# A change to a kernel

A Trainium2 kernel in Tile. Each change is traced through the code before it is run; then its result is given, and at the end why.

## The inputs

From the reference program:

~~~python
D_MODEL = 1024
BATCH = 1
SEQ = 1024
DEPTH = 1
DEC_BATCH = 8
DEC_SEQ = 8
PAST_LEN = 8192
PAGE_SIZE = 128
N_HEADS_A = 4
HEAD_K = 128
HEAD_V = 128
QK_W = N_HEADS_A * HEAD_K
WIDTH_A = N_HEADS_A * HEAD_V
QKV_W = 2 * QK_W + WIDTH_A
CONV_W = 4
CHUNK = 64
POOL_WINDOWS = (2, 4, 8, 16)
N_POOL_GROUPS = 4
POOL_GROUP = 128
WIDTH_B = N_POOL_GROUPS * POOL_GROUP
POOL_HIST = 15
D_FF = 4 * D_MODEL
EPS = 1e-6
IN_SPLITS = (QK_W, QK_W, WIDTH_A, WIDTH_A, N_HEADS_A, N_HEADS_A, WIDTH_B, D_MODEL, D_MODEL)
IN_W = 2 * QK_W + 2 * WIDTH_A + 2 * N_HEADS_A + WIDTH_B + 2 * D_MODEL
kernel_name = 'hybrid_gdn_pool_decoder_step'
_drawn_inputs = setup_inputs
def setup_inputs(seed: int = 0) -> dict:
    key = jax.random.key(seed)
    ks = jax.random.split(key, 24)
    f32 = jnp.float32
    def nrm(k, shape, scale):
        return jax.random.normal(k, shape, f32) * scale
    dt = jnp.exp(jax.random.uniform(ks[8], (DEPTH, N_HEADS_A), f32, math.log(1e-3), math.log(1e-1)))
    return {
        'x_prompt': nrm(ks[0], (BATCH, SEQ, D_MODEL), 1.0),
        'x_sample': nrm(ks[1], (DEC_BATCH, DEC_SEQ, D_MODEL), 1.0),
        'state_conv': nrm(ks[2], (DEPTH, DEC_BATCH, CONV_W - 1, QKV_W), 1.0),
        'state_pool': nrm(ks[3], (DEPTH, DEC_BATCH, POOL_HIST, WIDTH_B), 1.0),
        'state_ssm': nrm(ks[4], (DEPTH, DEC_BATCH, N_HEADS_A, HEAD_K, HEAD_V), 0.5),
        'w_in': nrm(ks[5], (DEPTH, D_MODEL, IN_W), D_MODEL ** -0.5),
        'w_conv': nrm(ks[6], (DEPTH, CONV_W, QKV_W), CONV_W ** -0.5),
        'a_log': jnp.log(jax.random.uniform(ks[7], (DEPTH, N_HEADS_A), f32, 1.0, 16.0)),
        'dt_bias': dt + jnp.log(-jnp.expm1(-dt)),
        'w_onorm': 1.0 + nrm(ks[9], (DEPTH, HEAD_V), 0.02),
        'w_pool_mix': nrm(ks[10], (DEPTH, N_POOL_GROUPS, POOL_GROUP, POOL_GROUP), POOL_GROUP ** -0.5),
        'pool_scale': 1.0 + nrm(ks[11], (DEPTH, WIDTH_B), 0.02),
        'w_a_out': nrm(ks[12], (DEPTH, WIDTH_A, D_MODEL), WIDTH_A ** -0.5),
        'w_b_out': nrm(ks[13], (DEPTH, WIDTH_B, D_MODEL), WIDTH_B ** -0.5),
        'w_o': nrm(ks[14], (DEPTH, D_MODEL, D_MODEL), D_MODEL ** -0.5),
        'g_attn': 1.0 + nrm(ks[15], (DEPTH, D_MODEL), 0.02),
        'g_mlp': 1.0 + nrm(ks[16], (DEPTH, D_MODEL), 0.02),
        'w_up': nrm(ks[17], (DEPTH, D_MODEL, D_FF), D_MODEL ** -0.5),
        'w_down': nrm(ks[18], (DEPTH, D_FF, D_MODEL), D_FF ** -0.5),
        'g_final': 1.0 + nrm(ks[19], (D_MODEL,), 0.02),
    }
def setup_inputs(seed=0):
    import zlib
    import numpy as np
    out = dict(_drawn_inputs(seed))
    spreads = {}
    factors = {'w_onorm': 8.0, 'pool_scale': 6.136, 'g_mlp': 3.396, 'g_final': 2.846}
    for name, (base, spread) in spreads.items():
        noise = np.random.default_rng([zlib.crc32(name.encode()), seed]).standard_normal(out[name].shape)
        drawn = base * np.exp(spread * noise) if base else spread * noise
        out[name] = jnp.asarray(drawn.astype(out[name].dtype))
    for name, factor in factors.items():
        out[name] = (out[name] * factor).astype(out[name].dtype)
    return out
~~~

## The kernel

This version passes the check below. Parts that the changes do not touch are left out, as marked.

~~~python
# ... lines 1 to 4 stand in the diff
import concourse.tile as tile
from concourse import mybir
F32 = mybir.dt.float32
F32R = mybir.dt.float32r
BF16 = mybir.dt.bfloat16
I32 = mybir.dt.int32
AF = mybir.ActivationFunctionType
ALU = mybir.AluOpType
PSUM = bass.MemoryType.PSUM
DRAM = bass.MemoryType.DRAM
P = 128
D = 1024
KD = D // P
NT = 1088
# ... lines 19 to 23 left out
EPS = 1e-6
WINS = (2, 4, 8, 16)
HIST = 15
CT, CB = 544, 272
G, ORDER = 8, (0, 3, 2, 1, 4, 5, 6)
# ... lines 29 to 34 left out
C_CNT = 1160
C_W = 1186
C_ID = C_W
def constants():
# ... lines 39 to 53 left out
    at = C_CNT
    for w in WINS:
        c[:, at:at + w - 1] = 1.0 / np.arange(1, w, dtype=np.float32)[None, :]
        at += w - 1
    return c
class Builder:
# ... lines 60 to 62 left out
    def name(self, s):
        self.n += 1
        return f"{s}_{self.n}"
    def tr(self, out, in_, k=P):
        self.nc.tensor.transpose(out=out, in_=in_, identity=self.ident[0:k, 0:k])
    def rsqrt(self, x, cols):
        v = self.nc.vector
        y = self.sm.tile([P, cols], F32, name=self.name("rs"), tag=f"rs{cols}", bufs=4)
        t = self.sm.tile([P, cols], F32, name=self.name("rt"), tag=f"rt{cols}", bufs=2)
        v.tensor_scalar(out=y.bitcast(I32), in0=x.bitcast(I32), scalar1=-0.5, scalar2=MAGIC,
                        op0=ALU.mult, op1=ALU.add)
        for _ in range(3):
            v.tensor_mul(t, y, y)
            v.scalar_tensor_tensor(out=t, in0=t, scalar=-0.5, in1=x, op0=ALU.mult, op1=ALU.mult)
            v.scalar_tensor_tensor(out=y, in0=t, scalar=1.5, in1=y, op0=ALU.add, op1=ALU.mult)
        return y
    def rsqrt1(self, y, s, scale, eps):
        v = self.nc.vector
        x, z, t = (self.sm.tile([P, 1], F32, name=self.name("r1"), tag=f"r1{i}", bufs=3)[0:s.shape[0], :] for i in range(3))
        v.tensor_scalar(out=x, in0=s, scalar1=scale, scalar2=eps, op0=ALU.mult, op1=ALU.add)
        v.tensor_scalar(out=y.bitcast(I32), in0=x.bitcast(I32), scalar1=-0.5, scalar2=MAGIC,
                        op0=ALU.mult, op1=ALU.add)
        v.tensor_scalar(out=z, in0=x, scalar1=-0.5, scalar2=None, op0=ALU.mult)
        for _ in range(3):
            v.scalar_tensor_tensor(out=t, in0=y, scalar=z, in1=y, op0=ALU.mult, op1=ALU.mult)
            v.scalar_tensor_tensor(out=y, in0=t, scalar=1.5, in1=y, op0=ALU.add, op1=ALU.mult)
# ... lines 89 to 97 left out
    def weights(self, src, kb, hi=None, lo=None, raw=None, pool=None, early=False):
# ... lines 99 to 101 left out
        if pool:
            hi, lo = self.big(F32R), self.big(F32R)
        elif hi is None:
            hi, lo = self.wtile("wh"), self.wtile("wl")
        hi, lo = hi[:, 0:D], lo[:, 0:D]
# ... lines 107 to 112 left out
    def wtile(self, tag):
# ... lines 114 to 116 left out
        return self.wp.tile([P, D], F32R, name=self.name(tag), tag=tag, bufs=2)
    def mm3(self, ps, wh, wl, xh, xl, first, last):
        mm = self.nc.tensor.matmul
        mm(ps, lhsT=wh, rhs=xh, start=first, stop=False)
        mm(ps, lhsT=wh, rhs=xl, start=False, stop=False)
        mm(ps, lhsT=wl, rhs=xh, start=False, stop=last)
# ... lines 123 to 130 left out
        ps = self.psmm()
# ... lines 132 to 139 left out
    def drain(self, steps):
        while True:
            try:
                next(steps)
            except StopIteration as e:
                return e.value
    def pump(self, pe, side=0):
        for q, ns in ((self.side, side), (self.bulk, pe)):
# ... lines 148 to 155 left out
    def finish_until(self, q, name):
        while any(n == name for n, _ in q):
# ... lines 158 to 162 left out
    def build(self):
        tc, nc = self.tc, self.nc
        with ExitStack() as ctx, ExitStack() as ctx2:
            self.cp = ctx.enter_context(tc.tile_pool(name="cp", bufs=1))
            self.sm = ctx.enter_context(tc.tile_pool(name="sm", bufs=1))
            self.wp = ctx.enter_context(tc.tile_pool(name="wp", bufs=1))
            self.st = ctx.enter_context(tc.tile_pool(name="st", bufs=1))
            self.dp = ctx.enter_context(tc.tile_pool(name="dp", bufs=1, space=DRAM))
            ctxp = ctx.enter_context(ExitStack())
            self.pm = ctxp.enter_context(tc.tile_pool(name="pm", bufs=1, space=PSUM))
            ctxh = ctx.enter_context(ExitStack())
            self.cq = ctxh.enter_context(tc.tile_pool(name="cq", bufs=1))
            self.hp = ctxh.enter_context(tc.tile_pool(name="hp", bufs=1))
            self.xT_d = self.dp.tile([KD, P, NT], F32, name="xT_d")
            self.x1_d = self.dp.tile([KD, P, NT], F32, name="x1_d")
            self.F_d = self.dp.tile([16, 7, P, CT], F32, name="F_d")
            self.on_d = self.dp.tile([H, P, NT], F32, name="on_d")
            self.ta_d = self.dp.tile([KD, P, NT], F32, name="ta_d")
            self.tb_d = self.dp.tile([KD, P, NT], F32, name="tb_d")
            self.tz_d = self.dp.tile([H, P, NT], F32, name="tz_d")
# ... lines 183 to 187 left out
            self.bulk, self.side, self.due = deque(), deque(), {}
            rp = ctx2.enter_context(tc.tile_pool(name="rp", bufs=1, reuse_waits="tile"))
            self.rp = rp
            with tc.tile_pool(name="p0", bufs=1, reuse_waits="tile") as self.p0:
                self.start()
            with tc.tile_pool(name="g", bufs=1, reuse_waits="tile") as self.g:
                cuts = (0,) + (2, 5, 9, 18)
                for h in range(H):
                    self.bulk.extend(("gate", self.gate(*f)) for f in fills[cuts[h]:cuts[h + 1]])
                    if h < H - 1:
                        self.bulk.append((h + 1, self.head(h + 1)))
# ... lines 199 to 203 left out
                for h in range(H):
                    self.finish_until(self.bulk, h)
                    self.finish_until(self.side, (h, 1))
                    qkv = self.qkv
                    self.pump(500, 0)
                    prep = self.prepare(h, qkv)
                    self.chain(h, *qkv[0:2], prep)
                while self.bulk or self.side:
# ... lines 212 to 241 stand in the diff
        nc, a = self.nc, self.a
        warm = self.p0.tile([P, 1], F32, name="warm")
        nc.vector.memset(warm, 0.0)
        nc.scalar.activation(out=warm, in_=warm, func=AF.Exp)
        self.xt, raws = [], []
# ... lines 247 to 250 left out
        for t in range(NCH):
            rows = P if t < 8 else 64
            x = self.p0.tile([P, D], F32, name=self.name("x"), tag="x", bufs=9)
            src = a["x_prompt"][0, t * P:(t + 1) * P, :] if t < 8 else a["x_sample"].rearrange("b t d -> (b t) d")
            nc.sync.dma_start(out=x[0:rows, :], in_=src)
            self.xt.append(x)
            for i in {2: (0, 1, 2)}.get(t, ()):
                raw = self.p0.tile([P, D], F32, name=self.name("raw"), tag="raw", bufs=3)
                nc.sync.dma_start(out=raw.rearrange("p (k c) -> p k c", k=KD),
                                  in_=self.w_in(i * 512).rearrange("(k p) c -> p k c", p=P))
                raws.append(raw)
        ps = self.psch()
        self.tr(ps[:, 0:8], vec[0:8, :], 8)
# ... lines 264 to 266 left out
        self.ss = self.sm.tile([P, NCH], F32, name="ss1")
        extra = [self.wp.tile([P, D], F32R, name=f"w{i}", tag="wr", bufs=2) for i in range(2)]
        self.first = [self.weights(None, KD, raw=raws[0], early=True), self.weights(None, KD, raw=raws[1], early=True),
                      self.weights(None, KD, raw=raws[2], hi=extra[0], lo=extra[1], early=True)]
        self.stats = [self.stats1(0)]
        self.norm1(0)
        self.bulk.append((0, self.head0(0)))
        for tb in range(1, 3):
            self.norm1(tb)
            self.finish_until(self.bulk, 0)
            self.bulk.append((0, self.head0(tb)))
        self.setup()
        self.finish_until(self.bulk, 0)
    def setup(self):
# ... lines 281 to 283 left out
        vec = self.p0.tile([P, D], F32, name="vecb", tag="x", bufs=9)[:, 0:P]
# ... lines 285 to 288 left out
        ps = self.psch()
        self.tr(ps[:, 0:61], vec[0:61, :], 61)
# ... lines 291 to 299 left out
        sc = [self.p0.tile([P, D], F32, name=f"sc{i}", tag="x", bufs=9) for i in range(2)]
# ... lines 301 to 303 left out
        sp = self.p0.tile([P, D], F32, name="sp", tag="x", bufs=9)[:, 0:512]
        nc.sync.dma_start(out=sp[0:120, :], in_=a["state_pool"].rearrange("o b t c -> (o b t) c"))
        self.scT = self.cq.tile([P, 12, 24], F32, name="scT")
        ps = self.psch()
        for m in range(12):
            self.tr(ps[:, m * 24:(m + 1) * 24], sc[m // 6][0:24, m % 6 * P:(m % 6 + 1) * P], 24)
        nc.vector.tensor_copy(self.scT.rearrange("p m t -> p (m t)"), ps[:, 0:288])
        self.spT = self.cq.tile([P, 4, 120], F32, name="spT")
        ps = self.psch()
        for m in range(4):
            self.tr(ps[:, m * 120:(m + 1) * 120], sp[0:120, m * P:(m + 1) * P], 120)
# ... lines 315 to 323 left out
    def stats1(self, tb):
        nc, ss = self.nc, self.ss
        n = TBS[tb][1]
        tiles = self.tiles1(tb)
        rstd = self.sm.tile([P, 3], F32, name=self.name("rstd"), tag="rs3", bufs=4)
        for j, (t, rows) in enumerate(tiles):
            junk = self.p0.tile([P, D], BF16, name=self.name("junk"), tag="junk", bufs=1)
            nc.scalar.activation(out=junk[0:rows, :], in_=self.xt[t][0:rows, :], func=AF.Square,
                                 accum_out=ss[0:rows, t:t + 1])
            self.rsqrt1(rstd[0:rows, j:j + 1], ss[0:rows, t:t + 1], 1.0 / D, EPS)
        psr = self.psch()
        for j, (t, rows) in enumerate(tiles):
            self.tr(psr[:, j * P:j * P + rows], rstd[0:rows, j:j + 1].broadcast_to([rows, P]), rows)
        rbc = self.p0.tile([P, 384], F32, name=self.name("rbc"), tag="rbc", bufs=2)
        nc.scalar.copy(out=rbc[:, 0:n], in_=psr[:, 0:n])
        return rbc
    def norm1(self, tb):
        nc = self.nc
        t0, n = TBS[tb]
        tiles = self.tiles1(tb)
        hi = self.hp.tile([P, KD, n], F32R, name=self.name("hi"), tag=f"hi{tb}", bufs=1)
        lo = self.hp.tile([P, KD, n], F32R, name=self.name("lo"), tag=f"lo{tb}", bufs=1)
        self.act.append((hi, lo))
        rbc = self.stats[tb]
        for k in range(KD):
# ... lines 349 to 357 left out
            if k % 4 == 0:
                xs = self.p0.tile([P, 4, 384], F32, name=self.name("xs"), tag="xs", bufs=2)
# ... lines 360 to 369 left out
    def gates(self):
        nc, a, v = self.nc, self.a, self.nc.vector
        A = self.g.tile([P, 512], F32, name="ga_", tag="o", bufs=2)
        B = self.g.tile([P, 512], F32, name="gb_", tag="o", bufs=2)
# ... lines 374 to 378 left out
        nc.scalar.copy(out=w[:, :, 0:8], in_=raw)
# ... lines 380 to 388 left out
        ps = self.pstr()
        for c in range(NCH):
            rows = P if c < 8 else 64
# ... lines 392 to 429 left out
        ps = self.psch()
# ... lines 431 to 443 left out
        ps = self.psch()
# ... lines 445 to 451 left out
        ps = self.psch()
# ... lines 453 to 457 left out
    def projected(self, m, tag, w):
        R = self.rp.tile([P, 1115], F32, name=self.name("R"), tag=tag, bufs=2)
# ... lines 460 to 463 left out
    def keep(self, state, tb, ps):
        nc = self.nc
        _, R, Rs = state
# ... lines 467 to 533 left out
    def prepare(self, h, qkv):
# ... lines 535 to 538 left out
        rows = lambda t, w: t[0:P * 512].rearrange("(p c) -> p c", c=512)[:, 0:w]
# ... lines 540 to 573 left out
        for _ in zip(*grow):
            self.pump(600, 600)
        return out
    def gt(self, tag, nb, bufs=2):
# ... lines 578 to 583 left out
        ps = self.pstr()
# ... lines 585 to 589 left out
    def products(self, h, qT, kT, c0, nb):
# ... lines 591 to 597 left out
        sq = self.sm.tile([P, 2, nb], F32, name=self.name("sqk"), tag=f"sqk{nb}", bufs=2)
# ... lines 599 to 606 left out
        def squares(src, which):
# ... lines 608 to 610 left out
            for i in range(nb):
                junk = g.tile([P, P], BF16, name=self.name("jk"), tag="jk", bufs=1)
# ... lines 613 to 615 left out
        ps = squares(kT, 1)
# ... lines 617 to 640 left out
    def grow(self, N, T, U):
# ... lines 642 to 648 left out
        Z = self.gt("Z", nb)
        ps = self.pstr()
# ... lines 651 to 655 left out
        ps = self.pstr()
# ... lines 657 to 661 left out
        Z = self.gt("Z", nb)
        ps = self.pstr()
# ... lines 664 to 670 left out
        ps = self.pstr()
# ... lines 672 to 682 left out
        Z = self.gt("Z", nb)
        ps = self.pstr()
# ... lines 685 to 687 left out
        nc.scalar.copy(out=Z[64:P, 0:256], in_=ps[64:P, 0:256])
        yield
        ps = self.pstr()
# ... lines 691 to 695 left out
    def chain(self, h, qT, kT, prep):
# ... lines 697 to 701 left out
        S = None
        for r in prep[0:2]:
            c0, nb, kd, vs, qk, U, br2, rq = (r[k] for k in ("c0", "nb", "kd", "vs", "qk", "U", "br2", "rq"))
            o = g.tile([P, 512], F32, name=self.name("o"), tag="o", bufs=2)
            for i in range(nb):
# ... lines 707 to 734 left out
                S = Sn
# ... lines 736 to 746 left out
    def small(self, tag, bufs=2):
# ... lines 748 to 760 left out
        ps = self.pstr()
# ... lines 762 to 802 left out
    def normed(self, h, c0, nb, o, rq):
        nc, v, g = self.nc, self.nc.vector, self.g
        so = self.sm.tile([P, nb], F32, name=self.name("so"), tag=f"so{nb}", bufs=2)
        for i in range(nb):
            junk = g.tile([P, P], BF16, name=self.name("jo"), tag="jo", bufs=1)
# ... lines 808 to 817 left out
        ps = self.pstr()
# ... lines 819 to 848 left out
    def pool_branch(self):
# ... lines 850 to 861 left out
        for gi, win in reversed(list(enumerate(WINS))):
            cnt = C_CNT + sum(WINS[:gi]) - gi
            w = self.weights(self.w_in(2056 + gi * P), KD)
            A, B = self.big(), self.big()
# ... lines 866 to 876 left out
            nc.gpsimd.tensor_copy(pt[:, gi, 0:15], A[:, NP:NP + 15])
            nc.gpsimd.tensor_copy(pt[:, gi, 15:79].rearrange("p (b t) -> p b t", t=8), As[:, :, HIST:23])
            L = HIST + NP
            src, srcs, step = A, As, 1
            other, others = B, Bs
            Cc = self.big() if win > 2 else None
            Cs = self.mx.tile([P, 8, 23], F32, name=self.name("Cs"), tag="As", bufs=4) if win > 2 else None
            while step < win:
                lo = 2 * step - 1
                v.tensor_tensor(out=other[:, lo:L], in0=src[:, lo:L], in1=src[:, lo - step:L - step], op=ALU.add)
                v.tensor_tensor(out=others[:, :, lo:23], in0=srcs[:, :, lo:23], in1=srcs[:, :, lo - step:23 - step],
                                op=ALU.add)
                if src is A:
                    src, srcs, other, others = other, others, Cc, Cs
                else:
                    src, srcs, other, others = other, others, src, srcs
                step *= 2
            pl = self.big()
            v.scalar_tensor_tensor(out=pl[:, win - 1:NP], in0=src[:, HIST + win - 1:L], scalar=1.0 / win,
                                   in1=A[:, HIST + win - 1:L], op0=ALU.mult, op1=ALU.subtract)
            v.tensor_tensor(out=pl[:, 0:win - 1], in0=src[:, HIST:HIST + win - 1], in1=C[:, cnt:cnt + win - 1],
                            op=ALU.mult)
            v.tensor_tensor(out=pl[:, 0:win - 1], in0=pl[:, 0:win - 1], in1=A[:, HIST:HIST + win - 1],
                            op=ALU.subtract)
            v.scalar_tensor_tensor(out=pl[:, NP:NT].rearrange("p (b t) -> p b t", t=8), in0=srcs[:, :, HIST:23],
                                   scalar=1.0 / win, in1=As[:, :, HIST:23], op0=ALU.mult, op1=ALU.subtract)
            pend.append((ticks + 3, self.pool_mix(gi, wm, pl)))
# ... lines 904 to 906 left out
        for f in self.rest:
            for i, _ in enumerate(f):
# ... lines 909 to 912 left out
        t = self.big()
        ps = self.psch()
        for gi in range(4):
            self.tr(ps[0:79, gi * P:(gi + 1) * P], pt[:, gi, :])
# ... lines 917 to 920 left out
    def pool_mix(self, gi, wm, pl):
        nc, v = self.nc, self.nc.vector
        hi, lo = self.big(F32R), self.big(F32R)
        for tb, (t0, n) in enumerate(TBS):
            ps = self.psch()
            nc.tensor.matmul(ps[:, 0:n], lhsT=wm[:, gi * P:(gi + 1) * P], rhs=pl[:, t0:t0 + n], start=True, stop=True)
            nc.scalar.activation(out=hi[:, t0:t0 + n], in_=ps[:, 0:n], func=AF.Copy, scale=self.p_scale(gi))
            v.scalar_tensor_tensor(out=lo[:, t0:t0 + n], in0=ps[:, 0:n], scalar=self.p_scale(gi),
                                   in1=hi[:, t0:t0 + n].bitcast(F32), op0=ALU.mult, op1=ALU.subtract)
            if tb < 2:
                yield True
        self.ob[gi] = hi, lo
    def sub(self, tiles):
        return lambda k, tb: tuple(t[:, TBS[tb][0]:TBS[tb][0] + TBS[tb][1]] for t in tiles[k])
    def split(self, hi, lo, f, eng=None):
        self.nc.scalar.copy(out=hi, in_=f)
        (eng or self.nc.vector).tensor_tensor(out=lo, in0=f, in1=hi.bitcast(F32), op=ALU.subtract)
    def gate_z(self, h):
# ... lines 939 to 941 left out
        hi, lo = self.big(F32R), self.big(F32R)
        for tb, (t0, n) in enumerate(TBS):
            on, t = self.tmp(), self.tmp()
            nc.gpsimd.dma_start(out=on[:, 0:n], in_=self.on_d[h, :, t0:t0 + n])
            nc.gpsimd.dma_start(out=t[:, 0:n], in_=self.tz_d[h, :, t0:t0 + n])
            v.tensor_tensor(out=on[:, 0:n], in0=on[:, 0:n], in1=t[:, 0:n], op=ALU.mult)
            self.split(hi[:, t0:t0 + n], lo[:, t0:t0 + n], on[:, 0:n])
# ... lines 949 to 956 stand in the diff
                u = []
                for i, (x, d) in enumerate(((self.oa, self.ta_d), (self.ob, self.tb_d))):
                    wk = [t[:, 4 * i:4 * i + 4, :] for t in w]
                    t = self.tmp()
# ... lines 961 to 963 left out
                    u.append(t)
                v.tensor_tensor(out=u[0][:, 0:n], in0=u[0][:, 0:n], in1=u[1][:, 0:n], op=ALU.add)
                for c in range(2):
                    lo, hi = max(t0, c * CT), min(t0 + n, (c + 1) * CT)
                    if lo < hi:
# ... lines 969 to 974 stand in the diff
        self.npp = getattr(self, "npp", -1) + 1
        return self.pp(("b1", "b2", "b1", "b3")[self.npp % 4])
    def halves(self, t):
# ... lines 978 to 985 stand in the diff
        cols = slice(c * CT, (c + 1) * CT)
        for i in range(KD):
            kt, j = i // 2, i % 2
            m = kt + 4 * j
            w = self.weights(self.a["w_o"][0, :, m * P:(m + 1) * P], KD)
            x = self.tmp()
            nc.sync.dma_start(out=x, in_=self.xT_d[m, :, cols])
            ps = self.ppn()
            for b in range(2):
                for k in range(KD):
                    xh, xl = (t[:, k % 2, b * CB:(b + 1) * CB] for t in self.mg[c][k // 2])
                    self.mm3(ps[:, b, 0:CB], w[0][:, k, :], w[1][:, k, :], xh, xl, k == 0, k == KD - 1)
            if c == 1 and i in (1, 4):
                self.norm2(0, self.acc0, i == 4)
            v.scalar_tensor_tensor(out=self.halves(x), in0=ps[:, :, 0:CB], scalar=0.5, in1=self.halves(x),
                                   op0=ALU.mult, op1=ALU.add)
            nc.gpsimd.dma_start(out=self.x1_d[m, :, cols], in_=x)
            if j == 0:
                F = self.fp.tile([P, 7, CB], F32, name=self.name("F"), tag="F", bufs=1)
            nc.scalar.activation(out=F[:, 2 * j:2 * j + 2, :], in_=self.halves(x), func=AF.Copy, scale=self.g_mlp(m))
            if i == 0:
                nc.scalar.activation(out=acc, in_=x, func=AF.Square)
            else:
                t = self.tmp()
                nc.scalar.activation(out=t, in_=x, func=AF.Square)
                nc.gpsimd.tensor_tensor(out=acc, in0=acc, in1=t, op=ALU.add)
# ... lines 1012 to 1017 stand in the diff
                sub(4, 1, 0)
                sub(5, 3, 4)
                sub(1, 3, 1)
                sub(6, 2, 5)
                for q, s in enumerate((0, 2, 5, 4, 1, 3, 6)):
                    self.split(ops[q][0][:, kt, :], ops[q][1][:, kt, :], F[:, s, :])
        if c == 0:
            self.acc0 = acc
        else:
            self.acc1 = acc
    def norm2(self, c, acc, second):
        nc, v = self.nc, self.nc.vector
        cuts = [(b, j, min(P, CB - j * P)) for b in range(2) for j in range(3)]
        if not second:
            ss = self.sm.tile([P, 6], F32, name=self.name("ss2"), tag="ms6", bufs=2)
            v.memset(ss, 1.0)
            ps = self.ppn()[:, 0, :]
            for n, (b, j, rows) in enumerate(cuts):
                nc.tensor.matmul(ps[0:rows, n:n + 1], lhsT=acc[:, b * CB + j * P:b * CB + j * P + rows],
                                 rhs=self.one, start=True, stop=True)
            for n, (b, j, rows) in enumerate(cuts):
                v.tensor_scalar(out=ss[0:rows, n:n + 1], in0=ps[0:rows, n:n + 1], scalar1=1.0 / D, scalar2=EPS,
                                op0=ALU.mult, op1=ALU.add)
            self.rstd2 = self.rsqrt(ss, 6)
            return
        ps = self.ppn()
        for n, (b, j, rows) in enumerate(cuts):
            self.tr(ps[:, b, j * P:j * P + rows], self.rstd2[0:rows, n:n + 1].broadcast_to([rows, P]), rows)
        nc.scalar.copy(out=self.halves(self.rb[:, c * CT:(c + 1) * CT]), in_=ps[:, :, 0:CB])
    def a_raw(self, i):
        if not hasattr(self, "raws"):
            self.raws, self.aops, self.ss_ = {}, {}, {}
        if i < 16 and i not in self.raws:
            tag = ("wr", "wl")[i % 2]
            self.raws[i] = [self.wp.tile([P, 4, 256], F32, name=self.name("raw"), tag=tag, bufs=2) for _ in range(2)]
            for j, t in enumerate(self.raws[i]):
                self.nc.sync.dma_start(out=t, in_=self.a["w_up"][0, j * 512:(j + 1) * 512, i * 256:(i + 1) * 256]
                                       .rearrange("(k p) c -> p k c", p=P))
    def a_op(self, i, q):
        if i >= 16:
            return
        nc, v = self.nc, self.nc.vector
        half = lambda t, n: t[:, :, n * P:(n + 1) * P]
        r0, r1 = self.raws[i]
        a11, a21, a12, a22 = half(r0, 0), half(r0, 1), half(r1, 0), half(r1, 1)
        if q == 2:
            self.ss_[i] = self.fp.tile([P, 3, 512], F32, name=self.name("S"), tag="F", bufs=1)
        S = [self.ss_[i][:, n, :].rearrange("p (k c) -> p k c", k=4) for n in range(3)] if q >= 2 else None
        if q == 2:
            v.tensor_tensor(out=S[0], in0=a21, in1=a22, op=ALU.add)
            v.tensor_tensor(out=S[1], in0=S[0], in1=a11, op=ALU.subtract)
        elif q == 4:
            v.tensor_tensor(out=S[2], in0=a11, in1=a21, op=ALU.subtract)
# ... lines 1071 to 1077 stand in the diff
    def product(self, i, q, ps, c, first):
        ah, al = self.aops[i, q]
        bh, bl = self.B[c][q]
        mm, out = self.nc.tensor.matmul, ps[:, c, 0:CB]
        for k in range(4):
# ... lines 1083 to 1085 left out
    def up_pair(self, i, cs, side):
        nc, v = self.nc, self.nc.vector
        sl = slice(cs[0], cs[-1] + 1)
        at = lambda t: self.halves(t)[:, sl, :]
        b1, b2, b3 = (self.pp(t) for t in ("b1", "b2", "b3"))
        c1, c16, c5, c167, h21 = (None,) * 5
        def run(q, ps, first):
            for c in cs:
                self.product(i, q, ps, c, first)
        def copied(ps, t=None):
            t = self.tmp() if t is None else t
            nc.scalar.copy(out=at(t), in_=ps[:, sl, 0:CB])
            return t
        def done(src, t, row, n):
            rb = self.rb.rearrange("p (c n t) -> p n c t", c=2, n=2)[:, n, sl, :]
            v.scalar_tensor_tensor(out=at(t), in0=src, scalar=0.0, in1=rb, op0=ALU.max, op1=ALU.mult)
            nc.scalar.activation(out=at(t), in_=at(t), func=AF.Square)
            if (row, n) != (0, 1):
                keep(t, (0, 1, 5)[row + n])
        def keep(t, q):
            nc.sync.dma_start(out=self.F_d[i, q].rearrange("p (c t) -> p c t", c=2)[:, sl, :], in_=at(t))
        def less(o, a, b, q):
            nc.gpsimd.tensor_tensor(out=at(o), in0=at(a), in1=at(b), op=ALU.subtract)
            keep(o, q)
# ... lines 1110 to 1164 stand in the diff
        for g in range(G):
            order = [(0, 0), (0, 1), (1, 1), (1, 0)]
            for n, (c, pp) in enumerate(order if g % 2 == 0 else [(1 - c, pp) for c, pp in order]):
                if g and n == 0:
# ... lines 1169 to 1199 stand in the diff
            _, _, f, args = self.ev.pop(0)
# ... lines 1201 to 1209 stand in the diff
        for j in range(2):
            src = self.a["w_down"][0, g * 512:(g + 1) * 512, pp * 512:(pp + 1) * 512]
            self.nc.sync.dma_start(out=r[j].rearrange("p (k c) -> p k c", k=2),
                                   in_=src.rearrange("(k j p) c -> j p k c", j=2, p=P)[j])
        self.raws[g, pp, "d"] = [[t.rearrange("p (n i c) -> p i n c", i=2, c=P)[:, i] for t in r] for i in range(2)]
    def da_sum(self, g, pp, q):
        po = self.nc.gpsimd
        (a11, a12), (a21, a22) = self.raws[g, pp, "d"]
        if (g, pp) not in self.ss_:
            if (g, pp) == (0, 0):
                t = self.fp.tile([P, 3, 512], F32, name=self.name("S"), tag="F", bufs=1)
                S = [t[:, n, :] for n in (0, 1, 2, 1)]
            else:
                t, u = (self.wp.tile([P, D], F32, name=self.name("S"), tag="wh", bufs=2) for _ in range(2))
                S = [z[:, n * 512:(n + 1) * 512] for z in (t, u) for n in range(2)]
            self.ss_[g, pp] = [s.rearrange("p (n c) -> p n c", c=P) for s in S]
        S = self.ss_[g, pp]
        if q == 3:
            po.tensor_tensor(out=S[0], in0=a21, in1=a22, op=ALU.add)
        elif q == 2:
            po.tensor_tensor(out=S[1], in0=S[0], in1=a11, op=ALU.subtract)
        elif q == 4:
            po.tensor_tensor(out=S[2], in0=a11, in1=a21, op=ALU.subtract)
        elif q == 5:
            po.tensor_tensor(out=S[3], in0=a12, in1=S[1], op=ALU.subtract)
# ... lines 1235 to 1253 stand in the diff
        xv = lambda i, n: self.xs[pp, i, c][:, :, n * CB:(n + 1) * CB]
        def run(q, ps, first):
            for j, g in enumerate(gs):
                ah, al = self.aops[g, pp, q]
                bh, bl = (t.rearrange("p (k t) -> p k t", k=2) for t in self.bops[g, c, q])
                for p in range(2):
                    for k in range(2):
                        for n, (l, r) in enumerate(((ah, bh), (ah, bl), (al, bh))):
                            nc.tensor.matmul(ps[:, p, 0:CB], lhsT=l[:, k, p, :], rhs=r[:, k, :],
                                             start=first and j + k + n == 0,
                                             stop=j == len(gs) - 1 and k == 1 and n == 2, skip_group_check=not first)
        def copied(ps):
            t = self.halves(self.tmp())
            nc.scalar.copy(out=t, in_=ps[:, :, 0:CB])
# ... lines 1268 to 1297 stand in the diff
            def side():
                self.t += len(gs)
                self.events(self.t)
                if todo:
# ... lines 1302 to 1341 stand in the diff
            nc.sync.dma_start(out=self.o["y_prompt"][0, t0:t0 + n, :], in_=y[0:n, :])
        if n < rows:
            nc.sync.dma_start(out=self.o["y_sample"].rearrange("b t d -> (b t) d")[t0 + n - NP:t0 + rows - NP, :],
                              in_=y[n:rows, :])
_INS = ["x_prompt", "x_sample", "state_conv", "state_pool", "state_ssm", "w_in", "w_conv", "a_log", "dt_bias",
# ... lines 1347 to 1351 left out
def kernel(**inputs):
    import concourse.bacc as bacc
    from concourse.bass_utils import run_bass_kernel_spmd
# ... lines 1355 to 1363 left out
    return tuple(r.results[0][f"out_{n}_dram"] for n, _ in _OUTS)
~~~

## The check

Each version is built for the chip and then run in the instruction-level simulator with its race detector on. The run must end, and the outputs must be finite and agree with the reference within bounds. A version can fail by a data race, a semaphore race, a deadlock, NaN or inf, wrong values, a read of memory that it has not written, or a refusal by the build. The simulator fills memory that was never written with NaN and refuses most reads of bytes that still belong to an earlier tile. Tile gives a tile its slot at its first write; tiles of one tag take their slots in the order in which the code first writes them, while other ready work may be reordered; a deadlock over slots is found when the kernel is built. The race detector takes semaphore waits and drains, with what follows from them, as order. Queue order serves between TensorE's matmuls and transposes, except in the row-tile case below; on another engine it does not order a compute instruction's write after an earlier compute instruction's read, whatever the distance. It also counts as data races, when nothing orders them, two engines on one PSUM bank and 32-partition quadrant, reads included; two matmuls from different row tiles of one tiling mode into one bank and quadrant; and two Pool instructions in which different Q7 cores both read or both write the same 16 partitions, the cores being counted from each operand's start partition. A wait on an engine's compute instruction covers its earlier compute instructions. Most reads of SBUF or PSUM bytes last written under another tensor's name are refused, padding included.

## Change 1, to the kernel above

~~~diff
--- before.py
+++ after.py
@@ -1,4 +1,5 @@
 from collections import deque
+from heapq import heappop, heappush
 from contextlib import ExitStack
 import numpy as np
 import concourse.bass as bass
@@ -212,30 +213,31 @@
                     self.pump(1e4, 1e4)
                 self.rest = [self.gate(*f) for f in fills[cuts[H]:]]
             ctx2.close()
-            right = lambda nm: ctx.enter_context(tc.tile_pool(name=nm, bufs=1, side="right", reuse_waits="tile"))
-            self.X = right("X")
+            right = lambda nm, to: to.enter_context(tc.tile_pool(name=nm, bufs=1, side="right", reuse_waits="tile"))
+            ctxx = ExitStack()
+            self.X = right("X", ctxx)
             with tc.tile_pool(name="mx", bufs=1, side="right", reuse_waits="tile") as self.mx:
                 self.pool_branch()
                 ctxh.close()
-                self.Ya = ctx.enter_context(tc.tile_pool(name="Ya", bufs=1, reuse_waits="tile"))
-                self.Yb = ctx.enter_context(tc.tile_pool(name="Yb", bufs=1, reuse_waits="tile"))
+                self.Y = ctx.enter_context(tc.tile_pool(name="Y", bufs=1, reuse_waits="tile"))
                 self.outs()
             del self.mx
             ctxp.close()
+            ctxx.close()
+            self.X = right("Z", ctx)
+            self.places = ([(-300, ("Y", n)) for n in (16, 17)] + [(-290, ("X", n)) for n in range(18)]
+                           + [(-270 + n // 8, ("Y", n)) for n in range(16)])
             with tc.tile_pool(name="pu", bufs=1, space=PSUM, reuse_waits="tile") as self.pu:
-                self.fp = right("fp")
+                self.fp = right("fp", ctx)
                 self.rb = self.fp.tile([P, NT], F32, name="rb")
                 self.B = []
                 self.project(0)
                 self.project(1)
-                self.up_all()
-                self.down_all()
+                with tc.manual_schedule():
+                    self.up_all()
+                    self.down_all()
     def big(self, dt=F32):
         return self.X.tile([P, NT], dt, name=self.name("big"), tag="big", bufs=18)
-    def bigy(self, dt=F32, b=False):
-        if b:
-            return self.Yb.tile([P, NT], dt, name=self.name("bigyb"), tag="bigyb", bufs=8)
-        return self.Ya.tile([P, NT], dt, name=self.name("bigy"), tag="bigy", bufs=10)
     def tmp(self):
         return self.st.tile([P, 544], F32, name=self.name("tmp"), tag="tmp", bufs=5)
     def start(self):
@@ -949,8 +951,8 @@
         self.oa.append((hi, lo))
     def outs(self):
         nc, v = self.nc, self.nc.vector
-        self.mg = [[tuple(self.bigy(F32R, not c).rearrange("p (m t) -> p m t", m=2) for _ in range(2)) for _ in range(4)]
-                   for c in range(2)]
+        y = [self.place(("Y", n), F32R).rearrange("p (m t) -> p m t", m=2) for n in range(16)]
+        self.mg = [[(y[8 * c + 2 * k], y[8 * c + 2 * k + 1]) for k in range(4)] for c in range(2)]
         for m in range(KD):
             w = self.weights([self.a[k][0, :, m * P:(m + 1) * P] for k in ("w_a_out", "w_b_out")], KD)
             for tb, (t0, n) in enumerate(TBS):
@@ -969,6 +971,13 @@
                         g = self.mg[c][m // 2]
                         at = slice(lo - c * CT, hi - c * CT)
                         self.split(g[0][:, m % 2, at], g[1][:, m % 2, at], u[0][:, lo - t0:hi - t0])
+    def place(self, at, dt):
+        pool, n = at
+        return {"X": self.X, "Y": self.Y}[pool].tile([P, NT], dt, name=self.name("z"), tag=f"z{n}", bufs=1)
+    def slot(self, until, dt=F32R):
+        at = heappop(self.places)[1]
+        heappush(self.places, (until, at))
+        return self.place(at, dt)
     def pp(self, tag="b1"):
         return self.pu.tile([P, 2, 512], F32, name=self.name("pp"), tag=tag, bufs={"b1": 2}.get(tag, 1))
     def ppn(self):
@@ -978,8 +987,7 @@
         return t.rearrange("p (b t) -> p b t", b=2)
     def project(self, c):
         nc, v = self.nc, self.nc.vector
-        home = lambda q: self.big(F32R) if c == 0 or q < 2 else self.bigy(F32R, q < 6)
-        ops = [tuple(home(q).rearrange("p (k t) -> p k t", k=4) for _ in range(2)) for q in range(7)]
+        ops = [tuple(self.slot(2 * q - 12).rearrange("p (k t) -> p k t", k=4) for _ in range(2)) for q in range(7)]
         self.B.append(ops)
         home = (self.fp, "tq") if c == 0 else (self.st, "acc")
         acc = home[0].tile([P, CT], F32, name=self.name("acc"), tag=home[1], bufs=1)
@@ -1012,6 +1020,7 @@
             if j == 1:
                 if i == KD - 1 and c == 1:
                     self.a_raw(0)
+                    self.a_raw(1)
                     self.a_op(0, 0)
                     self.a_op(0, 1)
                 sub = lambda o, a, b: v.tensor_tensor(out=F[:, o, :], in0=F[:, a, :], in1=F[:, b, :], op=ALU.subtract)
@@ -1071,7 +1080,7 @@
         elif q == 5:
             v.tensor_tensor(out=S[1], in0=a12, in1=S[1], op=ALU.subtract)
         src = (a11, a12, S and S[1], S and S[0], S and S[2], S and S[1], a22)[q]
-        t = self.bigy(F32R)
+        t = self.slot(q - 216 if i == 0 else 14 * (i - 16) + 2 * q + 2)
         hi, lo = (t[:, n * 512:(n + 1) * 512].rearrange("p (k c) -> p k c", k=4) for n in range(2))
         self.split(hi, lo, src)
         self.aops[i, q] = hi, lo
@@ -1110,55 +1119,61 @@
         def plus(ps, t):
             v.tensor_tensor(out=at(t), in0=at(t), in1=ps, op=ALU.add)
         run(0, b1, True)
+        side(0)
         c1 = copied(b1, self.fp.tile([P, CT], F32, name=self.name("tq"), tag="tq", bufs=1))
-        side(0)
         run(1, b2, True)
+        side(1)
         plus(b2[:, sl, 0:CB], c1)
         done(at(c1), c1, 0, 0)
-        side(1)
         run(2, b1, False)
+        side(2)
         c16 = copied(b1)
-        side(2)
         run(3, b3, True)
+        side(3)
         c5 = copied(b3)
-        side(3)
         run(4, b1, False)
+        side(4)
         c167 = copied(b1)
         plus(at(c167), c5)
         done(at(c5), c5, 1, 1)
-        side(4)
         run(5, b3, False)
+        side(5)
         plus(b3[:, sl, 0:CB], c16)
         done(at(c16), c16, 0, 1)
         t2, t4 = (self.wp.tile([P, D], F32, name=self.name("t24"), tag="wh", bufs=2)[:, 0:CT] for _ in range(2))
         less(c167, c16, c1, 3)
         less(c16, c5, c16, 4)
         less(t2, c5, c167, 2)
-        side(5)
         run(6, b1, False)
+        side(6)
         h21 = self.tmp()
         done(b1[:, sl, 0:CB], h21, 1, 0)
         less(t4, h21, t2, 6)
-        side(6)
     def up_all(self):
         def first(q):
+            self.t += 1
             if q + 2 < 7:
                 self.a_op(0, q + 2)
-            if q == 0:
-                self.a_raw(1)
             if q in (1, 4):
                 self.norm2(1, self.acc1, q == 4)
+        def second(q):
+            self.t += 1
+            if q == 0:
+                self.a_raw(2)
+            self.a_op(1, q)
+        self.t = -224
         self.up_pair(0, (0,), first)
-        self.up_pair(0, (1,), lambda q: self.a_op(1, q))
+        self.up_pair(0, (1,), second)
         for i in range(1, 16):
             def side(q):
+                self.t += 2
                 if q == 0:
-                    self.a_raw(i + 1)
+                    self.a_raw(i + 2)
                 self.a_op(i + 1, q)
                 if i == 14 and q == 3:
                     self.plan_down()
                 elif i == 15:
-                    self.events(2 * q - 12)
+                    self.events(self.t)
             self.up_pair(i, (0, 1), side)
     def plan_down(self):
         self.steps, self.t = [], 0
@@ -1169,31 +1184,34 @@
                     self.steps[-1][0].append(g)
                 else:
                     self.steps.append(([g], c, pp))
-        use, t = {}, 0
+        use, self.until, t = {}, {}, 0
         for gs, c, pp in self.steps:
             for n, q in enumerate(ORDER):
                 for j, g in enumerate(gs):
-                    use.setdefault(("A", g, pp, q), t + n * len(gs) + j)
-                    use.setdefault(("B", g, c, q), t + n * len(gs) + j)
+                    for k in (("A", g, pp, q), ("B", g, c, q)):
+                        use.setdefault(k, t + n * len(gs) + j)
+                        self.until[k] = t + n * len(gs) + j + 1
             t += 7 * len(gs)
         self.end, self.bops, self.ev = t, {}, []
         at = lambda t, f, *args: self.ev.append((t, len(self.ev), f, args))
         for (kind, g, n, q), u in use.items():
             if kind == "B":
                 at(u - 13, self.db_load, g, n, q)
-                at(u - 5, self.db_op, g, n, q)
+                at(u - 6, self.db_op, g, n, q)
+                at(u - 5, self.low, "B", g, n, q)
             else:
                 u = 2 * u - 8 if (g, n) == (0, 0) else u
                 if q == 0:
-                    at(u - 16, self.da_raw, g, n)
+                    at(u - 20, self.da_raw, g, n)
                 if 2 <= q < 6:
-                    at(max(u - 9, -12), self.da_sum, g, n, q)
-                at(u - 5, self.da_op, g, n, q)
+                    at(max(u - 10, -12), self.da_sum, g, n, q)
+                at(u - 6, self.da_op, g, n, q)
+                at(u - 5, self.low, "A", g, n, q)
         for n, (pp, c) in enumerate(((0, 0), (1, 0), (1, 1), (0, 1))):
             at(7 * n - 8, self.x_load, pp, c)
         at(self.end - 40, self.g_load)
         self.ev.sort(key=lambda e: e[:2])
-        self.xs, self.ys = {}, {}
+        self.xs, self.ys, self.lows = {}, {}, {}
         self.events(-15)
     def events(self, t):
         while self.ev and self.ev[0][0] <= t:
@@ -1201,9 +1219,9 @@
             f(*args)
     def x_load(self, pp, c):
         for i in range(2):
-            x = self.xs[pp, i, c] = self.bigy(b=True).rearrange("q (p t) -> q p t", p=2)
+            x = self.xs[pp, i, c] = self.slot(1e6, F32).rearrange("q (p t) -> q p t", p=2)
             for p in range(2):
-                self.nc.scalar.dma_start(out=x[:, p, :], in_=self.x1_d[4 * pp + 2 * p + i, :, c * CT:(c + 1) * CT])
+                self.nc.sync.dma_start(out=x[:, p, :], in_=self.x1_d[4 * pp + 2 * p + i, :, c * CT:(c + 1) * CT])
     def da_raw(self, g, pp):
         tag = ("wr", "wl")[pp]
         r = [self.wp.tile([P, D], F32, name=self.name("raw"), tag=tag, bufs=2) for _ in range(2)]
@@ -1235,19 +1253,25 @@
     def da_op(self, g, pp, q):
         (a11, a12), (a21, a22) = self.raws[g, pp, "d"]
         S = self.ss_.get((g, pp), (None,) * 4)
-        t = self.big(F32R) if pp else self.bigy(F32R)
+        t = self.slot(self.until["A", g, pp, q])
         hi, lo = (t[:, n * 512:(n + 1) * 512].rearrange("p (n c) -> p n c", c=P) for n in range(2))
-        self.split(hi, lo, (a11, a12, S[1], S[0], S[2], S[3], a22)[q])
+        f = (a11, a12, S[1], S[0], S[2], S[3], a22)[q]
+        self.nc.scalar.copy(out=hi, in_=f)
+        self.lows["A", g, pp, q] = hi, lo, f
         self.aops[g, pp, q] = [t.rearrange("p (k b) c -> p k b c", k=2) for t in (hi, lo)]
     def db_load(self, g, c, q):
-        t = self.big(F32R)
+        t = self.slot(self.until["B", g, c, q])
         hi, lo = (t[:, n * CT:(n + 1) * CT] for n in range(2))
         self.nc.sync.dma_start(out=lo.bitcast(F32).rearrange("p (k t) -> p k t", k=2),
                                in_=self.F_d[2 * g:2 * g + 2, q, :, c * CB:(c + 1) * CB].rearrange("k p t -> p k t"))
         self.bops[g, c, q] = hi, lo
     def db_op(self, g, c, q):
         hi, lo = self.bops[g, c, q]
-        self.split(hi, lo, lo.bitcast(F32))
+        self.nc.scalar.copy(out=hi, in_=lo.bitcast(F32))
+        self.lows["B", g, c, q] = hi, lo, lo.bitcast(F32)
+    def low(self, *k):
+        hi, lo, f = self.lows.pop(k)
+        self.nc.vector.tensor_tensor(out=lo, in0=f, in1=hi.bitcast(F32), op=ALU.subtract)
     def down_step(self, gs, c, pp, side):
         nc, v, po = self.nc, self.nc.vector, self.nc.gpsimd
         b1, b2, b3 = (self.pp(t) for t in ("b1", "b2", "b3"))
@@ -1268,30 +1292,15 @@
             return t
         def add(x, t, eng):
             eng.tensor_tensor(out=x, in0=x, in1=t, op=ALU.add)
-        run(0, b1, True)
-        c1 = copied(b1)
-        add(xv(0, 0), c1, po)
-        side()
-        run(3, b3, True)
-        add(xv(1, 1), b3[:, :, 0:CB], v)
-        side()
-        run(2, b1, False)
-        c16 = copied(b1)
-        add(xv(0, 1), c16, po)
-        side()
-        run(1, b2, True)
-        add(xv(0, 0), b2[:, :, 0:CB], v)
-        side()
-        run(4, b1, False)
-        c167 = copied(b1)
-        add(xv(1, 1), c167, po)
-        side()
-        run(5, b3, False)
-        add(xv(0, 1), b3[:, :, 0:CB], v)
-        side()
-        run(6, b1, False)
-        add(xv(1, 0), b1[:, :, 0:CB], v)
-        side()
+        for q in ORDER:
+            b = {0: b1, 3: b3, 2: b1, 1: b2, 4: b1, 5: b3, 6: b1}[q]
+            run(q, b, q in (0, 1, 3))
+            side()
+            if q in (0, 2, 4):
+                x = xv(*{0: (0, 0), 2: (0, 1), 4: (1, 1)}[q])
+                add(x, copied(b), po)
+            else:
+                add(xv(*{3: (1, 1), 1: (0, 0), 5: (0, 1), 6: (1, 0)}[q]), b[:, :, 0:CB], v)
     def down_all(self):
         todo = []
         for n, (gs, c, pp) in enumerate(self.steps):
@@ -1302,40 +1311,61 @@
                     todo.pop(0)()
             self.down_step(gs, c, pp, side)
             if n == len(self.steps) - 3:
-                todo.extend(lambda j=j, c=c, s=s: self.last_half(c, j, s) for j in range(5) for s in range(2))
+                self.outputs(c)
+                todo.extend(lambda j=j, c=c: self.last_tile(c, j, (0, 1)) for j in range(5))
+                todo.append(lambda c=c: self.last_rstd(c))
             elif n == len(self.steps) - 2:
-                todo.extend(lambda j=j, c=c: self.last_half(c, j, 1) for j in range(5))
+                self.outputs(c)
+                todo.extend(lambda j=j, c=c: (self.last_tile(c, j, (1,)), self.last_out(1 - c, j)) for j in range(5))
         for f in todo:
             f()
         for j in range(5):
-            self.last_half(c, j, 0)
+            self.last_tile(c, j, (0,))
+        self.last_rstd(c)
+        for j in range(5):
+            self.last_out(c, j)
     def g_load(self):
-        self.gf = self.big()[:, 0:D]
+        self.gf = self.slot(1e6, F32)[:, 0:D]
         self.nc.gpsimd.dma_start(out=self.gf, in_=self.a["g_final"].unsqueeze(0).broadcast_to([P, D]))
-    def last_half(self, c, j, s):
+    def outputs(self, c):
+        sq = self.sm.tile([P, 2, 6], F32, name=self.name("sqf"), tag="sqf", bufs=2)
+        self.nc.vector.memset(sq, 0.5)
+        self.ys[c] = sq, [self.slot(1e6, F32)[:, 0:D] for _ in range(5)], {}
+    def last_tile(self, c, j, halves):
         nc, v = self.nc, self.nc.vector
+        sq, y, held = self.ys[c]
         rows = min(P, CT - j * P)
-        if (c, j) not in self.ys:
-            sq = self.sm.tile([P, 2], F32, name=self.name("sqf"), tag="sqf", bufs=6)
-            self.ys[c, j] = self.big()[0:rows, 0:D], sq[0:rows, :]
-        y, sq = self.ys[c, j]
-        half = slice(s * 512, (s + 1) * 512)
-        ps = self.ppn()[0:rows, 0, :] if c == 0 and s == 0 else self.pp()[0:rows, 0, :]
-        for m in range(4):
-            self.tr(ps[:, m * P:(m + 1) * P], self.xs[s, m % 2, c][:, m // 2, j * P:j * P + rows])
-        junk = self.tmp()[0:rows, 0:512]
-        nc.scalar.activation(out=junk, in_=ps, func=AF.Square, accum_out=sq[:, s:s + 1])
-        done = (c, j, "half") in self.ys
-        self.ys[c, j, "half"] = True
-        if not done:
-            v.tensor_tensor(out=y[:, half], in0=ps, in1=self.gf[0:rows, half], op=ALU.mult)
-            return
-        ms, rstd = (self.sm.tile([P, 1], F32, name=self.name(t), tag=t, bufs=2)[0:rows, :] for t in ("msf", "rsf"))
-        v.tensor_tensor(out=ms, in0=sq[:, 0:1], in1=sq[:, 1:2], op=ALU.add)
-        self.rsqrt1(rstd, ms, 1.0 / D, EPS)
-        other = slice((1 - s) * 512, (2 - s) * 512)
-        nc.scalar.activation(out=y[:, other], in_=y[:, other], func=AF.Copy, scale=rstd)
-        v.scalar_tensor_tensor(out=y[:, half], in0=ps, scalar=rstd, in1=self.gf[0:rows, half], op0=ALU.mult, op1=ALU.mult)
+        if len(halves) == 2 or j % 2 == 0:
+            self.pair = self.pp() if halves != (0,) or j != 2 else self.pp("b2")
+        for s in halves:
+            ps = self.pair[0:rows, s if len(halves) == 2 else j % 2, :]
+            for m in range(4):
+                self.tr(ps[:, m * P:(m + 1) * P], self.xs[s, m % 2, c][:, m // 2, j * P:j * P + rows])
+        for s in halves:
+            ps = self.pair[0:rows, s if len(halves) == 2 else j % 2, :]
+            junk = self.tmp()[0:rows, 0:512]
+            nc.scalar.activation(out=junk, in_=ps, func=AF.Square, accum_out=sq[0:rows, s, j:j + 1])
+            half = slice(s * 512, (s + 1) * 512)
+            if halves == (0,):
+                held[j] = ps
+            else:
+                v.tensor_tensor(out=y[j][0:rows, half], in0=ps, in1=self.gf[0:rows, half], op=ALU.mult)
+    def last_rstd(self, c):
+        v, sq = self.nc.vector, self.ys[c][0]
+        x = self.sm.tile([P, 6], F32, name=self.name("msf"), tag="ms6", bufs=2)
+        v.tensor_tensor(out=x, in0=sq[:, 0, :], in1=sq[:, 1, :], op=ALU.add)
+        v.tensor_scalar(out=x, in0=x, scalar1=1.0 / D, scalar2=EPS, op0=ALU.mult, op1=ALU.add)
+        self.ys[c, "rstd"] = self.rsqrt(x, 6)
+    def last_out(self, c, j):
+        nc, v = self.nc, self.nc.vector
+        _, ys, held = self.ys[c]
+        rows = min(P, CT - j * P)
+        y, rstd = ys[j][0:rows, :], self.ys[c, "rstd"][0:rows, j:j + 1]
+        todo = slice(512, D) if held else slice(0, D)
+        nc.scalar.activation(out=y[:, todo], in_=y[:, todo], func=AF.Copy, scale=rstd)
+        if held:
+            v.scalar_tensor_tensor(out=y[:, 0:512], in0=held[j], scalar=rstd, in1=self.gf[0:rows, 0:512],
+                                   op0=ALU.mult, op1=ALU.mult)
         t0 = c * CT + j * P
         n = max(0, min(rows, NP - t0))
         if n:
~~~

### Trace

1. The diff, in order.
   - The import adds heappush and heappop.
   - Pool "X" moves to its own stack `ctxx`. Pools "Ya" and "Yb" become "Y". A new right-side pool "Z" replaces X, and `self.places` is a heap of 36 places (18 X, 18 Y).
   - `up_all` and `down_all` go under `tc.manual_schedule()`.
   - `outs` takes Y 0..15 by `place`. `place` and `slot` are new: one tag per place, bufs=1.
   - `project` takes its 14 tiles per c from `slot(2 * q - 12)` and calls `a_raw(1)`. `a_op` takes its tile from `slot`.
   - `up_pair` moves `side(q)` in front of the evacuation of each product.
   - `up_all` counts `self.t` from -224, and pair 15 calls `self.events(self.t)`.
   - `plan_down` records `until` and moves the event times; a `low` event is split off.
   - `x_load`, `da_op` and `db_load` use `slot`; `x_load` moves to the sync queue.
   - `down_step` becomes a loop with `side()` before the evacuation.
   - The last tiles are rewritten with `outputs`, `last_tile`, `last_rstd` and `last_out`.

2. Places through projection. `self.places` holds Y 16 and 17 at -300, X 0..17 at -290 and Y 0..15 at -270 and -269. `project(0)` pops 14: Y16, Y17 and 12 of X. `project(1)` pops the last 6 of X, then 8 of Y 0..7, which held `mg[0]`; those were last read in `project(0)`. That leaves Y 8..15, the `mg[1]` tiles. The first `a_op(0, 0)` sits in `project(1)` at i == KD - 1, after that iteration's matmuls on `mg[1]`. The suspicion of an early overwrite closes there.

3. Capacity in the up phase. B takes 2 x 7 x 2 = 28 places, so 8 remain for `a_op`, which needs 7 per i. For i >= 1, `a_op(i, q)` uses until = 14(i-16) + 2q + 2. The counter: -224 + 7 + 7 = -210 after pair 0, then `self.t += 2` per side, so side q of pair i is at -210 + 14(i-1) + 2(q+1) = 14(i-16) + 2q + 2. For i = 1, q = 0 that is -208, and until of (1, 0) is also -208. `a_op(2, 0)`, called in that side after `run(0, ...)`, pops a place due by then. The scheme is consistent up to here, with 1 spare place.

4. Raw tiles. `a_raw(i + 2)` in side 0 of pair i takes the tag of i, whose last `a_op(i, 6)` was issued in pair i-1. Each tag has 2 bufs and 2 tiles, so this closes. Pair 0 calls `a_raw(2)` in `second` at q == 0, after all `a_op(0, *)` calls in `first` and `project`, which also closes.

5. Does the counter keep its meaning to pair 15? At i == 14, q == 3 it stands at -20. That side then calls `plan_down`, whose first line is a context line of the diff: `self.steps, self.t = [], 0`. The counter jumps from -20 to 0. Sides 4, 5 and 6 of pair 14 bring it to 2, 4 and 6. In pair 15 the sides call `self.events(self.t)` with 8, 10, 12, 14, 16, 18 and 20. The old call was `self.events(2 * q - 12)`, giving -12 to 0, and the `until` scale still means those numbers. So each of these calls runs 20 ticks ahead. No printed line resets the counter, and `down_all` goes on with `self.t += len(gs)` from 20.

6. Is early harmless? Event order is unchanged, so pops come in the same sequence. But `slot` does not look at the time: it pops the smallest `until` and returns a tile on that place. If the place's old tile has readers later in program order, the first write must wait for them.

7. Run side 0 of pair 15 by hand. `events(-15)` ran in `plan_down` and fired `da_raw(0, 0)` (2*0 - 8 - 20 = -28) but no `da_op`. Now `events(8)` fires everything up to tick 8. In position order n, `da_op` for (0, 0) falls at 2n - 8 - 6 = -14, -12, ..., -2. `db_load(0, 0, q)` falls at n - 13 = -13, ..., -7. `x_load(0, 0)` is at -8 and takes 2 places. The second `da_op` set, (0, 1), and the second `db_load` set, c = 1, also fall at 1..7.

8. What the heap offers. One spare place is due no later than -12. At -12 there are 5: four B tiles of q = 0 and the `a_op(15, 0)` tile, all read by the `run(0, ...)` just issued. At -10 there are 5, read by `run(1, ...)`; at -8 there are 5, read by `run(2, ...)`; and so on to 0. So 6 places are usable when side 0 starts.

9. Count the pops. Through tick -8 there are 4 `da_op`, 6 `db_load` and 2 places of `x_load`, 12 pops. At -7 comes `db_load`, pop 13. At -6 comes `da_op(0, 0, 4)`, pop 14. (ORDER is (0, 3, 2, 1, 4, 5, 6), so n = 4 is q = 4.) Pops 1 to 6 cover the spare and -12, 7 to 11 cover -10, and 12 to 16 cover -8. Pop 14 is therefore a tile that `run(2, b1, False)` of pair 15 still has to read. Later `da_op`s in the same call get places due at -6 and beyond.

10. Is there a cycle? In `da_op` the first write of the place is `self.nc.scalar.copy(out=hi, in_=f)`. It is issued in side 0, before `c1 = copied(b1, ...)`, which is also `nc.scalar.copy`. The Trainium skill's page on PSUM states that the ScalarE queue is strict FIFO. So with this order kept:
    - the `da_op` copy waits for the release of a tile read by `run(2, b1, False)`;
    - `run(2, b1, False)` accumulates into the bank that `copied(b1)` reads, so it must follow that read;
    - `copied(b1)` sits behind the `da_op` copy on ScalarE.

    That closes into a circle.

11. Could reordering break it? The two phases are now under `with tc.manual_schedule():`, and what that mode does inside is not printed; its name and use point to written order. Even with reordering, about 40 pops in one side would have to be deferred, including sync-queue `db_load` and `x_load` DMAs standing ahead of the `keep` DMAs that free the 5 `tmp` buffers. A second circle runs there: `run(5)` must wait for its evacuations, and those evacuations for `tmp`.

12. Would wrong data come before it? Each early write is held by Tile until the old tile is released, so no read of foreign bytes comes first. `db_load` of g = 0 reads `F_d[0:2]`, written in pairs 0 and 1. The early DMA has its data.

13. Other places. `sqf` is [P, 2, 6] with `memset(sq, 0.5)`, so the ragged rows and column 5 are written before `rsqrt(x, 6)`. `low` pops what `da_op` or `db_op` stored one tick earlier, since u - 6 sorts before u - 5. `last_tile` puts two halves in two banks of one [P, 2, 512] tile, each 512 fp32, which fits a bank. All three close.

14. Weighing. The one fault found is the `self.t` reset in `plan_down`, which moves the down phase's slot requests 20 ticks ahead of the time base of `until`. From side 0 of pair 15 a ScalarE copy needs a place whose reader on TensorE cannot start until a later ScalarE copy has run. That is certain in written order and precedes any output. The forecast is a deadlock over slots, found at the build.

Verdict before the run: it deadlocks (chance of passing: 5 in 100).

### Result

The version deadlocked.

~~~text
DeadlockException: Deadlock detected!
Tile pp_1590_9265 (needed by I-9266, InstMatmult from kernel.py::68) is waiting for a slot of tag 'b3' of pool 'pu' (bufs=1); all of that tag's slots are held by pp_1576_9147.
If the tiles on a line above must be live at the same time, raise bufs= for their tag or give some of them another tag.
  line 1391, in kernel: with tile.TileContext(nc) as tc:
~~~

## Trying a fix

Step 5 names the fault: `plan_down` resets `self.t`. Tag `b3` held by `pp_1576_9147` while `pp_1590_9265` waits fits the jam of steps 7 to 11. The same early-event slip reaches tag `wh`: at -2, `da_sum(0, 1, 3)` writes its S tile before `t2` and `t4`, so its floor needs raising too.

~~~diff
--- before.py
+++ after.py
@@ -1177,5 +1177,5 @@
             self.up_pair(i, (0, 1), side)
     def plan_down(self):
-        self.steps, self.t = [], 0
+        self.steps = []
         for g in range(G):
             order = [(0, 0), (0, 1), (1, 1), (1, 0)]
@@ -1205,5 +1205,5 @@
                     at(u - 20, self.da_raw, g, n)
                 if 2 <= q < 6:
-                    at(max(u - 10, -12), self.da_sum, g, n, q)
+                    at(max(u - 10, 13 * n - 12), self.da_sum, g, n, q)
                 at(u - 6, self.da_op, g, n, q)
                 at(u - 5, self.low, "A", g, n, q)
~~~

Pair 15 now counts -12 to 0. By -12, -10 and -8 the pops are 4, 7 and 12 against 6, 11 and 16 usable places. The sums of (0, 1) start at 1, after `less(t4, h21, t2, 6)`, and still precede `da_op` at 2 and 3; otherwise S, `t2` and `t4` would need three `wh` slots of two. Places get tight near tick 203, where `g_load` has taken one, and the new final tiles have not run yet; that is the remaining risk. Chance of passing: 77 in 100.

The patched version deadlocked.

~~~text
DeadlockException: Deadlock detected!
Tile pp_1590_9265 (needed by I-9266, InstMatmult from kernel.py::68) is waiting for a slot of tag 'b3' of pool 'pu' (bufs=1); all of that tag's slots are held by pp_1576_9147.
If the tiles on a line above must be live at the same time, raise bufs= for their tag or give some of them another tag.
  line 1391, in kernel: with tile.TileContext(nc) as tc:
~~~

### A second try, on top of the first

The message is unchanged, so another fault stands before the ones patched, which did not set off this message; the first cause named the wrong source for it. The waiting `InstMatmult` is line 68, the transpose in `tr`. From `b3` of `up_pair(0, (0,), first)`, `pp_1576_9147`, the fourteenth name is the `ppn` tile of `norm2(1, self.acc1, True)` in `side(4)`: 1590. The two `project` calls take 16 `ppn` tiles and `norm2(0)` two, so this is index 19, 19 % 4 = 3, tag `b3`. That tag has one slot, held from `run(3, b3, True)` until the read after `run(5, b3, False)`, which the new `manual_schedule` keeps behind the transposes. The repair must issue them after that read. `side(6)` is the first such call, and only the (1,) call of pair 0 needs that half of `rb`.

~~~diff
--- before.py
+++ after.py
@@ -1155,6 +1155,6 @@
             if q + 2 < 7:
                 self.a_op(0, q + 2)
-            if q in (1, 4):
-                self.norm2(1, self.acc1, q == 4)
+            if q in (1, 6):
+                self.norm2(1, self.acc1, q == 6)
         def second(q):
             self.t += 1
~~~

At `side(6)` the read `plus(b3[:, sl, 0:CB], c16)` is already issued, so `b3` can be released, and `rb` for c = 1 is still written before its first reader. The norm2 at q == 1 gets index 18, tag `b1`, whose second slot is free. The later `last_tile` calls take `b1`, or `b2` after its last use. The counter and `wh` mends stay, since both faults follow from the code. Tight places near tick 203 and unseen left-out lines remain the risk. Chance of passing: 72 in 100.

The patched version passed the check.

The run confirms that moving the `b3` transposes to `side(6)` lets the build end and the check pass; the patched version was not run on a chip. It cures the fault and places the transposes of `norm2` and the copy after them behind products 5 and 6 in the written order. "must issue them after that read" is false: by the code, a tile from `self.pp()` at `side(4)` would take the second slot of `b1` and would serve too. "only the (1,) call" holds within pair 0; later pairs read that half too. The `self.t` and `wh` mends were never tested alone.

## Why change 1 failed

A callback that takes a slot its caller still holds needs the caller's release ordered before its own first write. `with tc.manual_schedule():` appears to bind TensorE to written order; that is inferred from its name and from the runs. Before the change the same choice of `b3` stood at `side(4)`, but the scheduler could delay the transposes past the evacuation, since neither `run(5, b3, False)` nor that evacuation needs them.

On a chip. The build stops while the instructions are being ordered, so no program exists and nothing reaches a chip.

The trace in hindsight. The forecast was right. It was reached by a wrong cause: step 14 puts the deadlock at "side 0 of pair 15", but the build stops at `side(4)` of `up_pair(0, (0,), first)`, over a PSUM slot. No step counts `ppn`'s rotation, although step 1 lists `manual_schedule`.

Step 11's "about 40 pops in one side" is 34: 14 `da_op`, 14 `db_load` and 6 for three `x_load`. Step 11 also rests on a guess about `manual_schedule`; the results fit a written order that binds there. Its "second circle" does not close: pair 15 takes four of the five `tmp` slots, and the `keep` DMAs that free those slots belong to earlier pairs and stand ahead of the early loads.

The numbers of steps 5, 7 and 8 recount correctly, and so do those of step 9 up to pop 14. Step 9's last sentence is false for the next two `da_op`s: they fall at -4 and -2, are pops 15 and 16, and still get places due at -8; only the (0, 1) set gets places due at -6 and beyond. The `self.t` reset they find is another fault by the code, and the patched version drops it with `self.steps = []`. With that alone mended, `da_sum(0, 1, 3)` would still come before `t2` and `t4` in tag `wh`, which no step weighs. The first try calls this "the same early-event slip", but it does not come from the reset: `max(u - 10, -12)` puts the sum at -2, which a counter without the reset reaches at `side(5)` of pair 15. No run reached either fault.

To carry over. When code is put under a fixed written order, list every tile that a callback takes while its caller holds a tile of the same tag, counting a rotating tag chooser to its actual index, and check that a slot is free at that point.
